# A change to a kernel

A Trainium2 kernel in Tile for eight cores. Each change is traced through the code before it is run; then its result is given, and at the end why.

## The inputs

From the reference program:

~~~python
D_MODEL = 1024
BATCH = 1
SEQ = 256
DEPTH = 2
GLA_HEADS = 4
GLA_KEY = D_MODEL // 2
GLA_VAL = D_MODEL
GLA_DK = GLA_KEY // GLA_HEADS
GLA_DV = GLA_VAL // GLA_HEADS
GLA_GATE_RANK = 16
GLA_TAU = 16.0
GLA_CHUNK = 64
GLA_SPLITS = (GLA_KEY, GLA_KEY, GLA_VAL, GLA_VAL, GLA_GATE_RANK)
GLA_COLS = 2 * GLA_KEY + 2 * GLA_VAL + GLA_GATE_RANK
RWKV_DIM = D_MODEL // 2
RWKV_HEAD = 64
RWKV_HEADS = RWKV_DIM // RWKV_HEAD
RWKV_DECAY_RANK = 64
RWKV_A_RANK = 64
RWKV_G_RANK = 128
RWKV_SPLITS = (RWKV_DIM, RWKV_DECAY_RANK, RWKV_DIM, RWKV_DIM, RWKV_A_RANK, RWKV_G_RANK)
RWKV_COLS = 3 * RWKV_DIM + RWKV_DECAY_RANK + RWKV_A_RANK + RWKV_G_RANK
RWKV_LN_EPS = 64e-5
N_IN = GLA_COLS + RWKV_COLS + 2 * D_MODEL
FFN_DIM = ((8 * D_MODEL // 3 + 255) // 256) * 256
N_EXPERTS = 8
MOE_TOP_K = 2
MOE_FFN = 7 * D_MODEL // 2
N_DENSE = (DEPTH + 1) // 2
N_MOE = DEPTH // 2
NORM_EPS = 1e-6
kernel_name = 'hybrid_gla_rwkv7_moe_adaln'
~~~

The reference program's inputs, by name, type and shape, before any split over the cores:

~~~text
x: bfloat16 [1, 256, 1024]
c: bfloat16 [1, 1024]
w_ada: bfloat16 [2, 1024, 6144]
b_ada: bfloat16 [2, 6144]
ln1_g: bfloat16 [2, 1024]
ln2_g: bfloat16 [2, 1024]
w_in: bfloat16 [2, 1024, 6928]
gla_alpha_up: bfloat16 [2, 16, 512]
gla_alpha_b: bfloat16 [2, 512]
gla_norm_g: bfloat16 [2, 1024]
gla_w_o: bfloat16 [2, 1024, 1024]
rwkv_mu: bfloat16 [2, 1792]
rwkv_w0: bfloat16 [2, 512]
rwkv_w2: bfloat16 [2, 64, 512]
rwkv_a0: bfloat16 [2, 512]
rwkv_a2: bfloat16 [2, 64, 512]
rwkv_g2: bfloat16 [2, 128, 512]
rwkv_k_k: bfloat16 [2, 512]
rwkv_k_a: bfloat16 [2, 512]
rwkv_r_k: bfloat16 [2, 8, 64]
rwkv_lnx_g: bfloat16 [2, 512]
rwkv_lnx_b: bfloat16 [2, 512]
rwkv_w_o: bfloat16 [2, 512, 1024]
w_out: bfloat16 [2, 1024, 1024]
ffn_w1: bfloat16 [1, 1024, 2816]
ffn_w3: bfloat16 [1, 1024, 2816]
ffn_w2: bfloat16 [1, 2816, 1024]
moe_router: bfloat16 [1, 1024, 8]
moe_w1: bfloat16 [1, 8, 1024, 3584]
moe_w3: bfloat16 [1, 8, 1024, 3584]
moe_w2: bfloat16 [1, 8, 3584, 1024]
lnf_g: bfloat16 [1024]
~~~

## The kernel

This version passes the check below. Parts that the changes do not touch are left out, as marked.

~~~python
import math
from concourse import mybir, bass
from concourse.masks import make_identity
from concourse.kernels.custom_comms import mesh
A = mybir.AluOpType
F = mybir.ActivationFunctionType
BF = mybir.dt.bfloat16
F32 = mybir.dt.float32
HF = mybir.dt.float16
X = mybir.AxisListType.X
G8 = [list(range(8))]
ALL = ("core_a", "core_b", "hbm")
KAP = 0.5 * math.exp(-0.5)
NM = 9
H0 = 16
def input_shard_spec():
    s = {}
    for n in ("ln1_g", "ln2_g", "gla_norm_g", "rwkv_w0", "rwkv_a0", "rwkv_k_k", "rwkv_k_a", "rwkv_lnx_g", "rwkv_lnx_b"):
        s[n] = (None, ALL)
    for n in ("rwkv_w2", "rwkv_a2", "rwkv_g2", "gla_w_o", "rwkv_w_o", "w_out", "ffn_w1", "ffn_w3", "ffn_w2"):
        s[n] = (None, None, ALL)
    s["x"] = (None, None, ALL)
# ... lines 23 to 30 left out
def kernel(tc, ins, outs):
    nc = tc.nc
    V, S, P, D, Q = nc.vector, nc.scalar, nc.gpsimd, nc.sync, nc.tensor
# ... lines 34 to 38 left out
    cst = tc.sbuf_pool(name="cst", bufs=1)
# ... lines 40 to 42 left out
    with cst as cst, wts as wts, act as act, psp as psp:
        cnt = [0]
        def ps(tag="ps"):
            cnt[0] += 1
            return psp.tile([128, 512], F32, name=f"ps{cnt[0]}", tag=tag, bufs=5 if tag == "ps" else 3)
        CLS = ((64, "s64", 14), (256, "s256", 2), (512, "s512", 8), (1024, "s1k", 10), (2048, "s2k", 5), (4160, "s4k", 4))
        MCLS = ((64, "m64", 4), (256, "m256", 8), (512, "m512", 18), (1024, "m1k", 15), (1040, "mlam", 2))
        GCLS = ((256, "g256", 4), (512, "g512", 12), (1024, "g1k", 14))
        mix = [None]
        def at(shape, dt, name, bufs=1, cls=CLS):
            n = math.prod(shape[1:]) * (4 if dt == F32 else 2)
            cnt[0] += 1
            for lim, tag, b in cls:
                if n <= lim:
                    return (act if cls is CLS else mix[0]).tile(shape, dt, name=f"{name}_{cnt[0]}", tag=tag, bufs=b)
        def mt(shape, dt, name):
            return at(shape, dt, name, cls=MCLS)
        def gt(shape, dt, name):
            return at(shape, dt, name, cls=GCLS)
        with tc.manual_schedule(engines={mybir.EngineType.Activation, mybir.EngineType.PE, mybir.EngineType.Pool}):
            ident = cst.tile([128, 128], BF, name="ident")
            make_identity(nc, ident[:])
            mhalf = cst.tile([128, 2], F32, name="mhalf")
            V.memset(mhalf[:], -0.5)
            ones_f = cst.tile([128, 64], F32, name="ones_f")
            V.memset(ones_f[:], 1.0)
            identf = cst.tile([128, 128], F32, name="identf")
            V.tensor_copy(identf[:], ident[:])
            ones_b = cst.tile([128, 128], BF, name="ones_b")
            V.memset(ones_b[:], 1.0)
            zb = cst.tile([128, 128], BF, name="zb")
            V.memset(zb[:], 0.0)
            k8 = cst.tile([8, 128], BF, name="k8")
            V.memset(k8[:], 1.0 / 1024.0)
            c64 = cst.tile([64, 64], BF, name="c64")
            V.memset(c64[:], 1.0 / 64.0)
            cen = cst.tile([64, 64], BF, name="cen")
            V.tensor_tensor(out=cen[:], in0=ident[:64, :64], in1=c64[:], op=A.subtract)
            mstr = cst.tile([128, 2, 128], F32, name="mstr")
            minc = cst.tile([128, 2, 128], F32, name="minc")
            mlow = cst.tile([128, 2, 128], F32, name="mlow")
            ustr = cst.tile([128, 128], BF, name="ustr")
            smask = cst.tile([128, 256], F32, name="smask")
            eps6 = cst.tile([128, 1], F32, name="eps6")
            eps5 = cst.tile([128, 1], F32, name="eps5")
            epsl = cst.tile([128, 1], F32, name="epsl")
            iota = cst.tile([128, 256], F32, name="iota")
            pr = cst.tile([8, 8], F32, name="pr")
            prb = cst.tile([8, 8], F32, name="prb")
            sel8 = cst.tile([8, 128], BF, name="sel8")
            ones8 = cst.tile([8, 128], F32, name="ones8")
            oh = cst.tile([8, 1], F32, name="oh")
            V.memset(smask[:], 1.0)
            V.memset(smask[:].rearrange("p (c t) -> p c t", t=64)[:, :, 0:1], 0.0)
            V.memset(eps6[:], 1e-6)
            V.memset(eps5[:], 1e-5)
            V.memset(epsl[:], 64e-5 / 4096.0)
            def late_consts():
                for m, op, cm, st in ((mstr, A.is_gt, -1, 1), (minc, A.is_ge, -1, 1), (mlow, A.is_gt, 1, -1)):
                    P.memset(m[:], 1.0)
                    P.affine_select(out=m[:], in_=m[:], pattern=[[0, 2], [st, 128]], compare_op=op, fill=0.0, base=0, channel_multiplier=cm)
                    if m is mstr:
                        V.tensor_copy(ustr[:], mstr[:, 0, :])
                V.memset(mstr[0:64, :, 64:128], 0.0)
                V.memset(minc[0:64, :, 64:128], 0.0)
# ... lines 108 to 115 left out
            def after(x, y, sync=True):
                c = mybir.DependencyClass.Sync if sync else mybir.DependencyClass.NoSync
                tc.add_manual_dep(x.ins, y.ins.name, mybir.DependencyInfo(c, mybir.DependencyReason.DATA), reason="order")
            xtok = act.tile([128, 2, 128], BF, name="xtok")
            vrs = [cst.tile([128, 128], BF, name=f"vr{i}") for i in range(4)]
# ... lines 121 to 125 left out
            def vload(g, name, src, n, w=128, c0=0, new=True, eng=None):
                if new:
                    row[name] = (g, nrow[g])
                    nrow[g] += n
                r = row[name][1]
                (eng or P).dma_start(out=vrs[g][r:r + n, c0:c0 + w], in_=src)
            def bada(g, l, q, eng):
                vload(g, f"bada{l}", ins["b_ada"][l].rearrange("(s c) -> s c", s=6)[:, bass.ds(q * 128, 128)], 6, eng=eng)
            S.preload_act_table_set("exp_and_others")
            vload(0, "c", ins["c"][0].rearrange("(k p) -> k p", p=128), 8, eng=D)
            D.dma_start(out=xtok[:], in_=ins["x"][0].rearrange("(t p) d -> p t d", p=128))
            bada(0, 0, apid, S)
            vload(0, "ln1", ins["ln1_g"][:, :], 2, eng=S)
            MU = [("rk", [(0, True, 64), (576, True, 64)]), ("vw", [(1088, True, 64), (512, False, 64)]), ("ad", [(1600, False, 64)]),
                  ("gd", [(1664, False, 128)])]
            for nm, parts in MU:
                c0 = 0
# ... lines 143 to 148 left out
            def late_q():
                def add(name, src, w):
                    row[name] = (3, nrow[3])
                    nrow[3] += 2
                    r = row[name][1]
                    queue.append(lambda: (vrs[3][r:r + 2, 0:w], src))
                for nm in ("k_a", "lnx_g", "lnx_b"):
                    add(nm, ins["rwkv_" + nm][:, :], 64)
                add("r_k", ins["rwkv_r_k"][:, 0, :], 64)
                add("alb", ins["gla_alpha_b"][:, :], 128)
                add("gng", ins["gla_norm_g"][:, :], 128)
                add("ln2", ins["ln2_g"][:, :], 128)
            row["bada1"], row["lnf"] = (2, 0), (2, 6)
            nrow[2] = 7
            rtb = cst.tile([128, 8], BF, name="rtb")
            queue = []
            issued = []
            def pump(n, gate=None, depth=4):
                for _ in range(min(n, len(queue))):
                    dst, src = queue.pop(0)()
                    i = D.dma_start(out=dst, in_=src)
                    if issued:
                        after(i, issued[-1], False)
                    if gate is not None:
                        after(i, gate)
                        gate = None
                    if len(issued) >= depth and dst.free_size() > 128:
                        after(i, issued[-depth])
                    issued.append(i)
            wada = [None, None]
            ada_r = {}
            def ada_q(ss):
                def mk(s_):
                    def f():
                        if wada[0] is None:
                            wada[0] = wts.tile([128, 8, 2, 128], BF, name="wada0", tag="moe", bufs=NM)
                        return wada[0][:, :, s_, :], ins["w_ada"][0].rearrange("(k p) c -> p k c", p=128)[:, :, bass.ds(spid * 128 + s_ * 1024, 128)]
                    return f
                queue.extend(mk(s_) for s_ in ss)
            def ada_block_q(l, i, base, n):
                def mk(h):
                    def f():
                        if (l, i) not in ada_r:
                            ada_r[l, i] = wts.tile([128, 8, 128 * n], BF, name=f"wadr{l}{i}", tag="moe", bufs=NM)
                        return ada_r[l, i][:, 4 * h:4 * h + 4, :], ins["w_ada"][l].rearrange("(k p) c -> p k c", p=128)[:, 4 * h:4 * h + 4, bass.ds(spid * 128 * (4 if l == 0 else 6) + base, 128 * n)]
                    return f
                queue.extend([mk(0), mk(1)])
            def small_q():
                queue.append(lambda: (vrs[2][0:6, :], ins["b_ada"][1].rearrange("(s c) -> s c", s=6)[:, bass.ds(spid * 128, 128)]))
                queue.append(lambda: (vrs[2][6:7, :], ins["lnf_g"][:].unsqueeze(0)))
                queue.append(lambda: (rtb[:], ins["moe_router"][0]))
            win = [None, None]
            WCOL = {"k": (64, 3088 + 576, 64, 64), "r": (0, 3088, 64, 64), "wd": (192, 3088 + 512, 0, 64), "v": (128, 3088 + 1088, 64, 64),
# ... lines 202 to 204 left out
            WA = ("k", "r", "wd", "v", "ad", "pa", "gd")
            WB = ("ga", "gb", "pg", "vg", "kg", "q")
            def win_q(l, names):
                def mk(nm, h):
                    def f():
                        if win[l] is None:
                            win[l] = wts.tile([128, 8, 1280], BF, name=f"win{l}", tag="win")
                        d0, s0, mul, w = WCOL[nm]
                        sl = slice(s0, s0 + w) if mul == 0 else bass.ds((spid // 2) * 128 + s0, w) if mul < 0 else bass.ds(spid * mul + s0, w)
                        ks = slice(0, 8) if h is None else slice(4 * h, 4 * h + 4)
                        return win[l][:, ks, d0:d0 + w], ins["w_in"][l].rearrange("(k p) c -> p k c", p=128)[:, ks, sl]
                    return f
                for nm in names:
                    queue.extend([mk(nm, 0), mk(nm, 1)] if l == 1 and WCOL[nm][3] == 128 else [mk(nm, None)])
            lw = [{}, {}]
            LW = {"w2": ([64, 64], lambda l: ins["rwkv_w2"][l]), "a2": ([64, 64], lambda l: ins["rwkv_a2"][l]),
# ... lines 221 to 224 left out
            def lw_q(l, names):
                def mk(nm):
                    def f():
                        shp, src = LW[nm]
                        lw[l][nm] = wts.tile(shp, BF, name=f"{nm}{l}", tag=nm, bufs=1 if nm in ("wo", "rwo", "wout") else 2)
                        return lw[l][nm][:], src(l)
                    return f
                queue.extend(mk(nm) for nm in names)
            MT = [(0, 128), (128, 128), (256, 96)]
            fw = {}
            def ffn_q():
                def one(nm):
                    def f(h):
                        def g():
                            if nm not in fw:
                                fw[nm] = wts.tile([128, 8, 352], BF, name="f" + nm, tag="moe", bufs=NM)
                            return fw[nm][:, 4 * h:4 * h + 4, :], ins["ffn_" + nm][0].rearrange("(k p) c -> p k c", p=128)[:, 4 * h:4 * h + 4, :]
                        return g
                    return [f(0), f(1)]
                def two(j, m0, M):
                    def f():
                        if "w2" not in fw:
                            fw["w2"] = wts.tile([128, 3, 8, 128], BF, name="fw2", tag="moe", bufs=NM)
                        return fw["w2"][:M, j, :, :], ins["ffn_w2"][0].rearrange("(r q) c -> q r c", r=8)[m0:m0 + M]
                    return f
# ... lines 250 to 252 left out
            MSUB = 4
            def moe_src(n, fc, i):
                k0, kn = i * 8 // MSUB, 8 // MSUB
                if n == "w2":
                    src = ins["moe_w2"][0, 0][fc * 512:(fc + 1) * 512, :].rearrange("(f p) c -> p f c", p=128)
                    return slice(k0 // 2, (k0 + kn) // 2), src[:, k0 // 2:(k0 + kn) // 2, :]
                return slice(k0, k0 + kn), ins["moe_" + n][0, 0].rearrange("(k p) c -> p k c", p=128)[:, k0:k0 + kn, fc * 512:(fc + 1) * 512]
            def moe_tile(n, fc):
                shp = [128, 4, 1024] if n == "w2" else [128, 8, 512]
                nmox[0] += 1
                if NM < nmox[0] <= NM + 5:
                    return mox[0].tile(shp, BF, name=f"m{n}{fc}", tag="mox", bufs=5)
                return wts.tile(shp, BF, name=f"m{n}{fc}", tag="moe", bufs=NM)
            def moe_q(fc):
                def mk(n, i):
                    def f():
                        if (n, fc) not in mw:
                            if fc == 2 and n != "w1":
                                t = wts.tile([128, 2, 8, 512], BF, name="mwin", tag="win")
                                mw["w3", fc], mw["w2", fc] = t[:, 0, :, :], t[:, 1, :, :].rearrange("p k c -> p (k c)").rearrange("p (f c) -> p f c", f=4)
                            else:
                                mw[n, fc] = moe_tile(n, fc)[:]
                        sl, src = moe_src(n, fc, i)
                        return mw[n, fc][:, sl, :], src
                    return f
# ... lines 278 to 284 left out
            FREE = len(queue)
# ... lines 286 to 307 left out
            def columns(g):
# ... lines 309 to 311 left out
                vec = cst.tile([128, n], F32, name=f"vec{g}")
                V.tensor_copy(vec[:], pv[:, 0:n])
                hlf = cst.tile([128, n], F32, name=f"hlf{g}")
                V.tensor_scalar(out=hlf[:], in0=vec[:], scalar1=0.5, scalar2=None, op0=A.mult)
                t = {"vec": vec, "hlf": hlf}
                if g & 1:
                    t["omv"] = cst.tile([128, n], F32, name=f"omv{g}")
                    V.tensor_scalar(out=t["omv"][:], in0=vec[:], scalar1=-1.0, scalar2=1.0, op0=A.mult, op1=A.add)
                    t["omh"] = cst.tile([128, n], F32, name=f"omh{g}")
                    V.tensor_scalar(out=t["omh"][:], in0=vec[:], scalar1=-0.5, scalar2=1.0, op0=A.mult, op1=A.add)
                tabs[g] = t
            def vc(name, l=0, n=128, t="vec", a=0):
                g, r = row[name]
                return tabs[g][t][a:n, r + l:r + l + 1]
# ... lines 326 to 331 left out
            rkb = [cst.tile([64, 64], HF, name=f"rkb{l}") for l in range(2)]
            cth = cst.tile([128, 8], F32, name="cth")
            S.activation(out=cth[:], in_=tabs[0]["vec"][:, 0:8], func=F.Tanh, scale=0.5)
            cact = cst.tile([128, 8], HF, name="cact")
            V.scalar_tensor_tensor(out=cact[:], in0=cth[:], scalar=1.0, in1=tabs[0]["hlf"][:, 0:8], op0=A.add, op1=A.mult)
            mod = cst.tile([128, 2, 6], F32, name="mod")
            def adaln_first():
                for s_ in (1, 0):
                    pm = ps()
                    for k in range(8):
                        Q.matmul(pm[:, 0:1], lhsT=wada[0][:, k, s_, :], rhs=cact[:, k:k + 1], start=k == 0, stop=k == 7)
                    V.tensor_scalar(out=mod[:, 0, s_:s_ + 1], in0=pm[:, 0:1], scalar1=vc("bada0", s_), scalar2=None, op0=A.add)
            def adaln_rest(l):
# ... lines 345 to 350 left out
                mo = cst.tile([128, nb], F32, name=f"mo{l}")
                V.tensor_copy(mo[:], pm[:, 0:nb])
                moA = cst.tile([128, 8, nb], F32, name=f"moA{l}")
# ... lines 354 to 357 left out
            gp = cst.tile([128, 4], F32, name="gp")
            gh = cst.tile([128, 4], F32, name="gh")
            def gains(l, i):
                s_, nm = ((1, "ln1"), (4, "ln2"))[i]
                V.scalar_tensor_tensor(out=gp[:, 2 * l + i:2 * l + i + 1], in0=mod[:, l, s_:s_ + 1], scalar=1.0, in1=vc(nm, l), op0=A.add, op1=A.mult)
            def gate_half(l):
                V.tensor_scalar(out=gh[:, 2 * l:2 * l + 1], in0=mod[:, l, 2:3], scalar1=0.5, scalar2=None, op0=A.mult)
            LN_SET, EXP_SET = "natural_log_exp_and_others", "exp_and_others"
            def allgather(dst, src, pat, sizes=None, stream=None):
                mesh.tile_mesh_allgather_device(tc, dst, src, pat, sizes, replica_groups=G8, stream=stream)
            NW = 19
# ... lines 369 to 387 left out
            hT = [act.tile([128, 8, 272], HF, name="hT")] * 2
            for h in hT[:1]:
                V.memset(h[:, :, H0 - 1:H0], 0.0)
            def normed(l, which, nw=NW):
                i = 2 * l + which
                rs = rstd(xT_cur[0], f"{l}{which}", nw)
                xg = at([128, 256], F32, "xg", 2)
                P.tensor_scalar(out=xg[:], in0=xT_cur[0][:], scalar1=gp[:, i:i + 1], scalar2=None, op0=A.mult)
                xs = at([128, 256], F32, "xs", 2)
                V.tensor_tensor(out=xs[:], in0=xg[:], in1=rs[:], op=A.mult)
                hm = at([128, 256], HF, "hm", 2)
                sh = mod[:, l, 3 * which:3 * which + 1]
                V.tensor_scalar(out=hm[:], in0=xs[:], scalar1=sh, scalar2=None, op0=A.add)
                return xs, hm, sh
            xT_cur = [xT]
            wz = cst.tile([128, 256], BF, name="wz")
            V.memset(wz[:], 0.0)
            def warm(n):
                p = ps()
                for _ in range(n):
                    Q.matmul(p[:, 0:256], lhsT=ident[:], rhs=wz[:], start=True, stop=True)
            ts = lambda j: slice(j * 128, (j + 1) * 128)
            def halves(t):
                return t.rearrange("p (j t) -> p j t", j=2)
            def chunks(t):
                return t.rearrange("p (c t) -> p c t", t=64)
            rtf = cst.tile([128, 8], F32, name="rtf")
            shb = cst.tile([128, 128], F32, name="shb")
            shA = cst.tile([128, 8], F32, name="shA")
            shr = cst.tile([128, 8], F32, name="shr")
            def shift_terms():
                V.tensor_copy(rtf[:], rtb[:])
                V.tensor_scalar(out=shb[:], in0=mod[:, 1, 3:4].to_broadcast([128, 128]), scalar1=1.0, scalar2=None, op0=A.mult)
                allgather(shA[:].unsqueeze(2), shb[:, 0:1], "R p f -> S p R f")
                psr = ps()
                Q.matmul(psr[:, 0:8], lhsT=shb[:], rhs=rtf[:], start=True, stop=True)
                V.tensor_copy(shr[:], psr[:, 0:8])
            def mixer(l):
# ... lines 426 to 432 left out
                def proj(c0, M):
                    p = ps()
                    first = None
                    for k in range(8):
                        i = Q.matmul(p[:M, 0:257], lhsT=w[:, k, c0:c0 + M], rhs=h[:, k, H0 - 1:H0 + 256], start=k == 0, stop=k == 7)
                        first = first or i
                    return p, first
                def gproj(p, a_, c0):
                    for k in range(8):
                        i = Q.matmul(p[:, a_ * 256:a_ * 256 + 256], lhsT=w[:, k, c0:c0 + 128], rhs=h[:, k, H0:H0 + 256], start=k == 0, stop=k == 7)
                    return i
                def shift_tmp(p, nm, M):
                    t = mt([128, 256], F32, "shtmp")
                    S.activation(out=t[:M], in_=p[:M, 1:257], func=F.Identity, scale=vc("mu" + nm, l, M, "omv"))
                    return t
                def shifted(o, p, t, nm, a, b):
                    V.scalar_tensor_tensor(out=o, in0=p[a:b, 0:256], scalar=vc("mu" + nm, l, b, "vec", a), in1=t[a:b, :], op0=A.mult, op1=A.add)
# ... lines 450 to 474 left out
                p_gab = ps("pg")
# ... lines 476 to 517 left out
                AR = mt([64, 2, 2, 128], BF, "AR")
                def seg(ap):
                    return ap.rearrange("p (j c) t -> p j c t", j=2)
                def arv(a_):
                    return AR[:, :, a_, :].rearrange("p j (c t) -> p j c t", c=2)
# ... lines 523 to 534 left out
                pz2 = ps("pg")
# ... lines 536 to 538 left out
                p_g = ps("pg")
# ... lines 540 to 545 left out
                Y = mt([128, 2, 128], HF, "Y")
# ... lines 547 to 571 left out
                G = {}
                def g1():
                    V.scalar_tensor_tensor(out=sil[:], in0=thp[:], scalar=1.0, in1=p_g[:, 0:256], op0=A.add, op1=A.mult)
                    lz = gt([128, 256], F32, "lz")
                    S.activation(out=lz[:], in_=ez[:], func=F.Ln, bias=1.0)
                    la = gt([128, 256], F32, "la")
                    P.tensor_tensor(out=la[:], in0=mnz[:], in1=lz[:], op=A.subtract)
                    bc = gt([128, 256], F32, "bc")
                    V.tensor_tensor_scan(out=bc[:], data0=smask[:], data1=la[:], initial=0.0, op0=A.mult, op1=A.add)
                    G["bc"] = bc
# ... lines 582 to 595 left out
                    pat = ps("pg")
# ... lines 597 to 600 left out
                    pvk = ps("pg")
# ... lines 602 to 625 left out
                def g5():
                    sqo = gt([128, 256], BF, "sqo")
                    pO = ps("pg")
                    for j in range(2):
                        Q.matmul(pO[:, ts(j)], lhsT=G["vk"][:, j, :], rhs=G["att"][:, j, :], start=True, stop=False)
                        for hf_ in range(2):
                            n = 2 * j + hf_
                            if n:
                                Q.matmul(pO[:, n * 64:n * 64 + 64], lhsT=G[n][:], rhs=G["qe"][:, n * 64:n * 64 + 64], start=False, stop=hf_ == 1)
                    G["pO"], G["sqo"] = pO, sqo
                def g5b():
                    pO, sqo = G["pO"], G["sqo"]
                    S.activation(out=sqo[:], in_=pO[:, 0:256], func=F.Square)
                    po1 = ps("pg")
                    Q.matmul(po1[0:1, 0:256], lhsT=ones_b[:, 0:1], rhs=sqo[:], start=True, stop=True)
                    sso = gt([1, 256], BF, "sso")
                    V.tensor_copy(sso[:], po1[0:1, 0:256])
                    sso8 = gt([8, 256], BF, "sso8")
                    allgather(sso8[:], sso[:], "R p f -> S (R p) f")
                    og = gt([128, 256], F32, "og")
                    V.scalar_tensor_tensor(out=og[:], in0=pO[:, 0:256], scalar=vc("gng", l, 128, "hlf"), in1=sil[:], op0=A.mult, op1=A.mult)
                    G.update(og=og, sso8=sso8)
                def g6():
                    warm(12)
                    po2 = ps("pg")
# ... lines 651 to 665 left out
                E = {}
                def e1():
                    pg_ = ps()
                    Q.matmul(pg_[:64, 0:256], lhsT=d["g2"][:], rhs=sg[:], start=True, stop=True)
                    E["gT"] = mt([64, 256], F32, "gT")
                    S.activation(out=E["gT"][:], in_=pg_[:64, 0:256], func=F.Copy)
                    pbk = ps()
                    for j in range(2):
                        Q.matmul(pbk[:, j * 128:j * 128 + 64], lhsT=bbar[:, ts(j)], rhs=ident[:64, :64], start=True, stop=True)
                        Q.matmul(pbk[:, j * 128 + 64:j * 128 + 128], lhsT=kbar[:, ts(j)], rhs=ident[:64, :64], start=True, stop=True)
                    BK = mt([128, 2, 2, 64], HF, "BK")
                    S.activation(out=BK[:].rearrange("p j a t -> p (j a t)"), in_=pbk[:, 0:256], func=F.Copy)
                    E["BK"] = BK
                def e2():
                    pA2 = ps()
                    for j in range(2):
                        Q.matmul(pA2[:, ts(j)], lhsT=bh[:, ts(j)], rhs=AR[:, j, 1, :], start=True, stop=True)
                        Q.matmul(pA2[:, 256 + j * 128:384 + j * 128], lhsT=kh[:, ts(j)], rhs=AR[:, j, 1, :], start=True, stop=True)
                    E["RbT"] = mt([128, 2, 128], HF, "RbT")
                    V.tensor_tensor(out=E["RbT"][:], in0=halves(pA2[:, 0:256]), in1=minc[:], op=A.mult)
                    E["RkT"] = mt([128, 2, 128], HF, "RkT")
                    V.tensor_tensor(out=E["RkT"][:], in0=halves(pA2[:, 256:512]), in1=minc[:], op=A.mult)
                def e3():
                    pbn = ps()
                    Q.matmul(pbn[:64, 0:256], lhsT=rkb[l][:], rhs=rkk[:], start=True, stop=True)
                    bon = mt([64, 256], F32, "bon")
                    V.tensor_tensor(out=bon[:], in0=pbn[:64, 0:256], in1=vb, op=A.mult)
                    E["bl"] = mt([64, 256], F32, "bl")
                    P.tensor_scalar(out=E["bl"][:], in0=bon[:], scalar1=vc("lnx_b", l, 64), scalar2=None, op0=A.add)
                def e0():
                    V.tensor_tensor(out=AkT[:], in0=halves(pK[:, 0:256]), in1=mstr[:], op=A.mult)
                    pR = ps()
                    for j in range(2):
                        Q.matmul(pR[:, j * 128:j * 128 + 64], lhsT=AR[:, j, 0, :], rhs=ident[:64, :64], start=True, stop=True)
                        Q.matmul(pR[:, j * 128 + 64:j * 128 + 128], lhsT=AkT[:, j, :], rhs=Vc[:, j, :], start=True, stop=True)
                    R = mt([128, 256], HF, "R")
                    S.activation(out=R[:], in_=pR[:, 0:256], func=F.Copy)
                    E["R"] = R
                def e6():
                    S.activation(out=thg[:], in_=gdT[:], func=F.Tanh, scale=0.5)
                    S.activation(out=thp[:], in_=p_g[:, 0:256], func=F.Tanh, scale=0.5)
                    S.preload_act_table_set(LN_SET)
                    P.tensor_scalar(out=sg[:], in0=thg[:], scalar1=0.5, scalar2=0.5, op0=A.mult, op1=A.add)
                def e7():
                    S.activation(out=vgT[:], in_=p_g[:, 256:512], func=F.Copy)
                    if l == 0:
                        pump(N0W)
                rkk = mt([64, 256], HF, "rkk")
                def e5():
                    shifted(rT[:], p_rk, t, "rk", 0, 64)
                    V.tensor_tensor(out=arv(1), in0=seg(chunks(rT[:])), in1=seg(Lam), op=A.mult)
                    P.tensor_tensor(out=rkk[:], in0=rT[:], in1=kp[:], op=A.mult)
                YX = [(Y, Xm)]
# ... lines 719 to 732 left out
                def apply(i):
                    pr_ = ps()
                    for j in range(2):
                        Q.matmul(pr_[:, ts(j)], lhsT=YX[i][0][:, j, :], rhs=E["R"][:, ts(j)], start=True, stop=True)
                    Rn = mt([128, 256], HF, "R")
                    V.tensor_tensor(out=Rn[:], in0=pr_[:, 0:256], in1=E["R"][:], op=A.add)
                    E["R"] = Rn
# ... lines 740 to 776 left out
                R = E["R"]
# ... lines 778 to 783 left out
                for n in (0, 2, 1):
# ... lines 785 to 787 left out
                    Q.matmul(pe, lhsT=BK[sl, j, 0, :], rhs=Rv[sl, j, 1, :], start=True, stop=False)
                    Q.matmul(pe, lhsT=BK[sl, j, 1, :], rhs=Vc[sl, j, :], start=False, stop=True)
                    if n:
                        Q.matmul(pH[n % 2][:64, j * 128 + 64:j * 128 + 128], lhsT=Rv[sl, j, 0, :], rhs=BK[sl, j, 0, :], start=True, stop=True)
# ... lines 792 to 813 left out
                for j in range(2):
                    Q.matmul(pY[:64, ts(j)], lhsT=Rv[:, j, 1, :], rhs=RbT[:, j, :], start=True, stop=False)
                    Q.matmul(pY[:64, ts(j)], lhsT=Vc[:, j, :], rhs=RkT[:, j, :], start=False, stop=False)
                    for hf_ in range(2):
                        n = 2 * j + hf_
                        if n:
                            Q.matmul(pY[:64, n * 64:n * 64 + 64], lhsT=Sb[n][:], rhs=Qm[:, j, hf_ * 64:hf_ * 64 + 64], start=False, stop=hf_ == 1)
                g5()
                g5b()
# ... lines 823 to 825 left out
                lnv = mt([64, 256], F32, "lnv")
                S.activation(out=lnv[:], in_=pvr[:64, 0:256], func=F.Ln, bias=epsl[:64, 0:1])
                rsd = mt([64, 256], F32, "rsd")
                S.activation(out=rsd[:], in_=lnv[:], func=F.Exp, scale=-0.5)
                y1 = mt([64, 256], F32, "y1")
                V.scalar_tensor_tensor(out=y1[:], in0=pY[:64, 0:256], scalar=vc("lnx_g", l, 64), in1=rsd[:], op0=A.mult, op1=A.mult)
# ... lines 832 to 838 left out
                uaA = G["uaA"]
                pump(N1 if l == 0 else 2 * MSUB, None, 2)
                pyb = ps()
                for k in range(4):
# ... lines 843 to 862 left out
            def ffn(l):
                _, hm, _ = normed(l, 1)
                h = hT[1]
                allgather(h[:, :, H0:H0 + 256], hm[:], "R p f -> S p R f")
                S.preload_act_table_set(EXP_SET)
                acs = []
                first = None
                for j, (m0, M) in enumerate(MT):
# ... lines 871 to 875 left out
                    if j == 0:
                        pump(N2, None, 2)
                    th = at([128, 256], F32, "fth", 2)
                    S.activation(out=th[:M], in_=p1[:M, 0:256], func=F.Tanh, scale=0.5)
                    u = at([128, 256], F32, "fu", 2)
                    V.scalar_tensor_tensor(out=u[:M], in0=th[:M], scalar=1.0, in1=p1[:M, 0:256], op0=A.add, op1=A.mult)
# ... lines 882 to 890 left out
                gate_half(1)
                pump(N4, None, 2)
                warm(8)
                p = ps()
                for j, (m0, M) in enumerate(MT):
                    for k in range(8):
                        Q.matmul(p[:, 0:256], lhsT=fw["w2"][:M, j, k, :], rhs=acs[j][:M, k, :], start=j == 0 and k == 0, stop=j == 2 and k == 7)
                xn = at([128, 256], F32, "xT", 2)
                V.scalar_tensor_tensor(out=xn[:], in0=p[:, 0:256], scalar=mod[:, l, 5:6], in1=xT_cur[0][:], op0=A.mult, op1=A.add)
                xT_cur[0] = xn
            W = 256
            def moe(l):
                i3 = 2 * l + 1
                sq = at([128, 256], BF, "sq", 2)
                S.activation(out=sq[:], in_=xT_cur[0][:], func=F.Square)
                S.preload_act_table_set(LN_SET)
                xg = at([128, 256], F32, "xg", 2)
                V.tensor_scalar(out=xg[:], in0=xT_cur[0][:], scalar1=gp[:, i3:i3 + 1], scalar2=None, op0=A.mult)
                hm = at([128, 256], HF, "hm", 2)
                V.tensor_copy(hm[:], xg[:])
                pl = ps()
                for t in range(2):
                    Q.matmul(pl[:, 16 + t:17 + t], lhsT=sq[:, t * 128:(t + 1) * 128], rhs=ones_b[:, 0:1], start=True, stop=True)
                for t in range(2):
                    Q.matmul(pl[:, t * 8:(t + 1) * 8], lhsT=xg[:, t * 128:(t + 1) * 128], rhs=rtf[:], start=True, stop=True)
                lgp = at([128, 26], F32, "lgp")
                V.tensor_copy(lgp[:, 18:26], shr[:])
                V.tensor_copy(lgp[:, 0:18], pl[:, 0:18])
                lgA = at([128, 8, 26], F32, "lgA")
                allgather(lgA[:], lgp[:], "R p f -> S p R f")
                pt = ps()
                for t in range(2):
                    Q.matmul(pt[:, t * 128:(t + 1) * 128], lhsT=hm[:, t * 128:(t + 1) * 128], rhs=ident[:], start=True, stop=True)
                hk = at([128, 2, 128], HF, "hk")
                V.tensor_copy(hk[:].rearrange("p t d -> p (t d)"), pt[:, 0:256])
                hkA = at([128, 8, 256], HF, "hkA")
                allgather(hkA[:], hk[:].rearrange("p t d -> p (t d)"), "R p f -> S p R f", None, "b")
                pb = [ps() for _ in range(4)]
                def clear(b_):
                    S.activation(out=halves(b_[:]), in_=wz[:].unsqueeze(1).to_broadcast([128, 2, 256]), func=F.Copy)
                clear(pb[0])
                clear(pb[1])
                warm(8)
                lgr = at([128, 26], F32, "lgr")
                V.tensor_reduce(out=lgr[:], in_=lgA[:].rearrange("p r e -> p e r"), axis=X, op=A.add)
                lnm = at([128, 2], F32, "lnm")
                S.activation(out=lnm[:], in_=lgr[:, 16:18], func=F.Ln, scale=1.0 / 1024.0, bias=eps6[:, 0:1])
                rst = at([128, 2], F32, "rst")
                S.activation(out=rst[:], in_=lnm[:], func=F.Exp, scale=-0.5)
                lg = at([128, 16], F32, "lg")
                mx = at([128, 2, 8], F32, "mx")
                for t in range(2):
                    V.scalar_tensor_tensor(out=lg[:, t * 8:(t + 1) * 8], in0=lgr[:, t * 8:(t + 1) * 8], scalar=rst[:, t:t + 1], in1=lgr[:, 18:26], op0=A.mult, op1=A.add)
                    V.max(out=mx[:, t, :], in_=lg[:, t * 8:(t + 1) * 8])
                le = at([128, 2], F32, "le")
                V.tensor_copy(le[:], lg[:].rearrange("p (t e) -> p t e", t=2)[:, :, bass.ds(vpid, 1)].rearrange("p t o -> p (t o)"))
# ... lines 947 to 952 left out
                V.tensor_tensor(out=sel[:], in0=le[:], in1=m2, op=A.is_ge)
                selb = at([128, 2], BF, "selb")
                V.tensor_copy(selb[:], sel[:])
                pp0, pp1 = ps("pg"), ps("pg")
                Q.matmul(pp0[:, 0:1], lhsT=ustr[:], rhs=selb[:, 0:1], start=True, stop=True)
                Q.matmul(pp1[:, 0:1], lhsT=ones_b[:], rhs=selb[:, 0:1], start=True, stop=False)
                Q.matmul(pp1[:, 0:1], lhsT=ustr[:], rhs=selb[:, 1:2], start=False, stop=True)
                pos = at([128, 2], F32, "pos")
                V.tensor_copy(pos[:, 0:1], pp0[:, 0:1])
                V.tensor_copy(pos[:, 1:2], pp1[:, 0:1])
                pc = ps("pg")
                for t in range(2):
                    Q.matmul(pc[0:1, 0:1], lhsT=selb[:, t:t + 1], rhs=ones_b[:, 0:1], start=t == 0, stop=t == 1)
                cn = at([1, 1], mybir.dt.int32, "cn")
                V.tensor_scalar(out=cn[:], in0=pc[0:1, 0:1], scalar1=1.0, scalar2=float(W), op0=A.max, op1=A.min)
                nreg = nc.values_load(cn[0:1, 0:1], engines=[mybir.EngineType.PE], min_val=1, max_val=W)
                sreg = Q.shape_register(0)
                Q.move_shape([sreg], [[(1, nreg)]])
                selr = at([128, 2], F32, "selr")
                V.tensor_tensor(out=selr[:], in0=sel[:], in1=rst[:], op=A.mult)
                Pm = at([128, 2, 256], HF, "Pm")
                for t in range(2):
                    V.tensor_scalar(out=Pm[:, t, :], in0=iota[:], scalar1=pos[:, t:t + 1], scalar2=selr[:, t:t + 1], op0=A.is_equal, op1=A.mult)
                ee = at([128, 2, 2], F32, "ee")
                S.activation(out=ee[:], in_=dd[:], func=F.Exp)
                S.preload_act_table_set(EXP_SET)
                clear(pb[2])
                clear(pb[3])
                den = at([128, 2], F32, "den")
                V.tensor_scalar(out=den[:], in0=ee[:, 0, :], scalar1=1.0, scalar2=None, op0=A.add)
                V.reciprocal(out=den[:], in_=den[:])
# ... lines 984 to 986 left out
                PW = at([128, 2, 256], BF, "PW")
                for t in range(2):
                    V.tensor_scalar(out=PW[:, t, :], in0=iota[:], scalar1=pos[:, t:t + 1], scalar2=cmb[:, t:t + 1], op0=A.is_equal, op1=A.mult)
                heT = at([128, 8, W], BF, "heT")
                for q4 in range(4):
                    pg = ps("pg")
                    for kk in range(2):
                        k = q4 * 2 + kk
                        for t in range(2):
                            i = Q.matmul(pg[:, kk * W:(kk + 1) * W], lhsT=hkA[:, k, t * 128:(t + 1) * 128], rhs=Pm[:, t, :], start=t == 0, stop=t == 1)
                    for kk in range(2):
                        k = q4 * 2 + kk
                        if kk == 0:
                            S.activation(out=heT[:, k, :], in_=pg[:, kk * W:(kk + 1) * W], func=F.Identity, bias=shA[:, k:k + 1])
                        else:
                            V.tensor_scalar(out=heT[:, k, :], in0=pg[:, kk * W:(kk + 1) * W], scalar1=shA[:, k:k + 1], scalar2=None, op0=A.add)
                pump(len(queue), i)
                ppt = ps("pg")
                for st in range(2):
                    for t in range(2):
                        Q.matmul(ppt[:, st * 256 + t * 128:st * 256 + (t + 1) * 128], lhsT=PW[:, t, st * 128:(st + 1) * 128], rhs=ident[:], start=True, stop=True)
                PT = at([128, 2, 256], BF, "PT")
                V.tensor_copy(PT[:], halves(ppt[:]))
                py = [ps("pg"), ps("pg"), ps("pg"), ps()]
                for b_ in py:
                    clear(b_)
                prev = None
                def down(prev):
                    fc, acs, wt2 = prev
                    order = [(ft, m) for ft in range(4) for m in range(8)] if fc < 6 else [(ft, m) for m in range(8) for ft in range(4)]
                    for ft, m in order:
                        Q.matmul(py[m // 2][:, (m % 2) * W:(m % 2) * W + W].shape_from_register(sreg), lhsT=wt2[:, ft, m * 128:(m + 1) * 128],
                                 rhs=acs[ft // 2][:, ft % 2, :].shape_from_register(sreg), start=fc == 0 and ft == 0 and m % 2 == 0, stop=fc == 6 and ft == 3 and m % 2 == 1)
                for fc in range(7):
                    wt1, wt3, wt2 = mw["w1", fc], mw["w3", fc], mw["w2", fc]
                    acs = []
                    for hh in range(2):
                        p1, p3 = pb[2 * hh], pb[2 * hh + 1]
                        for pp, wt in ((p1, wt1), (p3, wt3)):
                            for f2 in range(2):
                                ft = 2 * hh + f2
                                for k in range(8):
                                    Q.matmul(pp[:, f2 * W:(f2 + 1) * W].shape_from_register(sreg), lhsT=wt[:, k, ft * 128:(ft + 1) * 128],
                                             rhs=heT[:, k, :].shape_from_register(sreg), start=k == 0, stop=k == 7)
                        th = at([128, 512], F32, "mth")
                        S.activation(out=th[:], in_=p1[:], func=F.Tanh, scale=0.5)
                        u = at([128, 512], F32, "mu_")
                        V.scalar_tensor_tensor(out=u[:], in0=th[:], scalar=1.0, in1=p1[:], op0=A.add, op1=A.mult)
# ... lines 1035 to 1043 left out
                part = at([128, 8, 256], HF, "part")
                for q4 in range(4):
                    dst = yT[:, 2 * q4:2 * q4 + 2, :].rearrange("p m s -> p (m s)")
                    if q4 % 2 == 0:
                        S.activation(out=dst, in_=py[q4][:], func=F.Copy)
                    else:
                        V.tensor_copy(dst, py[q4][:])
                for q4 in range(4):
                    ptr = ps()
                    for st in range(2):
                        for mm in range(2):
                            Q.matmul(ptr[:, st * 256 + mm * 128:st * 256 + (mm + 1) * 128], lhsT=yT[:, 2 * q4 + mm, st * 128:(st + 1) * 128], rhs=ident[:], start=True, stop=True)
                    dst, src = ysb[:, :, q4 * 256:(q4 + 1) * 256], halves(ptr[:])
                    if q4 % 2 == 0:
                        S.activation(out=dst, in_=src, func=F.Copy)
                    else:
                        V.tensor_copy(dst, src)
                for q2 in range(4):
                    po = ps("pg")
                    for mm in range(2):
                        m = 2 * q2 + mm
# ... lines 1065 to 1088 left out
            mox[0] = moxpool.__enter__()
            pump(10, None, 2)
            moe(1)
            moxpool.__exit__(None, None, None)
            xf = xT_cur[0]
            yf = at([128, 256], HF, "yf")
            V.tensor_scalar(out=yf[:], in0=xf[:], scalar1=vc("lnf", 0), scalar2=None, op0=A.mult)
            sqf = at([128, 256], BF, "sqf")
            S.activation(out=sqf[:], in_=xf[:], func=F.Square)
            S.preload_act_table_set(LN_SET)
            pf, psf = ps(), ps()
            for t in range(2):
                Q.matmul(pf[:, t * 128:(t + 1) * 128], lhsT=yf[:, t * 128:(t + 1) * 128], rhs=ident[:], start=True, stop=True)
            for t in range(2):
                Q.matmul(psf[:, t:t + 1], lhsT=sqf[:, t * 128:(t + 1) * 128], rhs=ones_b[:, 0:1], start=True, stop=True)
            yk = at([128, 130], F32, "yk")
            V.tensor_copy(yk[:, 0:128].bitcast(HF), pf[:, 0:256])
            V.tensor_copy(yk[:, 128:130], psf[:, 0:2])
            ykA = at([128, 8, 130], F32, "ykA")
            allgather(ykA[:], yk[:], "R p f -> S p R f")
            sfs = at([128, 2], F32, "sfs")
            V.tensor_reduce(out=sfs[:], in_=ykA[:, :, 128:130].rearrange("p r t -> p t r"), axis=X, op=A.add)
            lnf_ = at([128, 2], F32, "lnf")
            S.activation(out=lnf_[:], in_=sfs[:], func=F.Ln, scale=1.0 / 1024.0, bias=eps6[:, 0:1])
            rf = at([128, 2], F32, "rf")
            S.activation(out=rf[:], in_=lnf_[:], func=F.Exp, scale=-0.5)
            for t in range(2):
                ob = at([128, 1024], BF, "ob")
                src = ykA[:, :, t * 64:(t + 1) * 64].bitcast(HF)
                dst = ob[:].rearrange("p (r d) -> p r d", r=8)
                if t == 0:
                    V.tensor_scalar(out=dst, in0=src, scalar1=rf[:, t:t + 1], scalar2=None, op0=A.mult)
                else:
                    S.activation(out=dst[:, 0:4, :], in_=src[:, 0:4, :], func=F.Copy, scale=rf[:, t:t + 1])
                    V.tensor_scalar(out=dst[:, 4:8, :], in0=src[:, 4:8, :], scalar1=rf[:, t:t + 1], scalar2=None, op0=A.mult)
                (D if t == 0 else S).dma_start(out=out[0, t * 128:(t + 1) * 128, :], in_=ob[:])
~~~

## The check

Each version is built for the chip and then run in the instruction-level simulator with its race detector on. The run must end, and the outputs must be finite and agree with the reference within bounds. A version can fail by a data race, a semaphore race, a deadlock, NaN or inf, wrong values, a read of memory that it has not written, or a refusal by the build. The simulator fills memory that was never written with NaN and refuses most reads of bytes that still belong to an earlier tile. Tile gives a tile its slot at its first write; tiles of one tag take their slots in the order in which the code first writes them, while other ready work may be reordered; a deadlock over slots is found when the kernel is built.

## Change 1, to the kernel above

~~~diff
--- before.py
+++ after.py
@@ -72,6 +72,8 @@
             V.memset(ones_b[:], 1.0)
             zb = cst.tile([128, 128], BF, name="zb")
             V.memset(zb[:], 0.0)
+            k128 = cst.tile([128, 1], BF, name="k128")
+            V.memset(k128[:], 1.0 / 1024.0)
             k8 = cst.tile([8, 128], BF, name="k8")
             V.memset(k8[:], 1.0 / 1024.0)
             c64 = cst.tile([64, 64], BF, name="c64")
@@ -903,19 +905,20 @@
                 i3 = 2 * l + 1
                 sq = at([128, 256], BF, "sq", 2)
                 S.activation(out=sq[:], in_=xT_cur[0][:], func=F.Square)
-                S.preload_act_table_set(LN_SET)
+                S.preload_act_table_set(EXP_SET)
                 xg = at([128, 256], F32, "xg", 2)
                 V.tensor_scalar(out=xg[:], in0=xT_cur[0][:], scalar1=gp[:, i3:i3 + 1], scalar2=None, op0=A.mult)
                 hm = at([128, 256], HF, "hm", 2)
                 V.tensor_copy(hm[:], xg[:])
                 pl = ps()
                 for t in range(2):
-                    Q.matmul(pl[:, 16 + t:17 + t], lhsT=sq[:, t * 128:(t + 1) * 128], rhs=ones_b[:, 0:1], start=True, stop=True)
+                    Q.matmul(pl[:, 16 + t:17 + t], lhsT=sq[:, t * 128:(t + 1) * 128], rhs=k128[:], start=True, stop=True)
                 for t in range(2):
                     Q.matmul(pl[:, t * 8:(t + 1) * 8], lhsT=xg[:, t * 128:(t + 1) * 128], rhs=rtf[:], start=True, stop=True)
                 lgp = at([128, 26], F32, "lgp")
                 V.tensor_copy(lgp[:, 18:26], shr[:])
-                V.tensor_copy(lgp[:, 0:18], pl[:, 0:18])
+                V.tensor_scalar(out=lgp[:, 16:18], in0=pl[:, 16:18], scalar1=1e-6 / 8.0, scalar2=None, op0=A.add)
+                V.tensor_copy(lgp[:, 0:16], pl[:, 0:16])
                 lgA = at([128, 8, 26], F32, "lgA")
                 allgather(lgA[:], lgp[:], "R p f -> S p R f")
                 pt = ps()
@@ -933,10 +936,8 @@
                 warm(8)
                 lgr = at([128, 26], F32, "lgr")
                 V.tensor_reduce(out=lgr[:], in_=lgA[:].rearrange("p r e -> p e r"), axis=X, op=A.add)
-                lnm = at([128, 2], F32, "lnm")
-                S.activation(out=lnm[:], in_=lgr[:, 16:18], func=F.Ln, scale=1.0 / 1024.0, bias=eps6[:, 0:1])
                 rst = at([128, 2], F32, "rst")
-                S.activation(out=rst[:], in_=lnm[:], func=F.Exp, scale=-0.5)
+                P.tensor_tensor(out=rst[:], in0=lgr[:, 16:18], in1=mhalf[:], op=A.pow)
                 lg = at([128, 16], F32, "lg")
                 mx = at([128, 2, 8], F32, "mx")
                 for t in range(2):
@@ -970,12 +971,11 @@
                 Q.move_shape([sreg], [[(1, nreg)]])
                 selr = at([128, 2], F32, "selr")
                 V.tensor_tensor(out=selr[:], in0=sel[:], in1=rst[:], op=A.mult)
-                Pm = at([128, 2, 256], HF, "Pm")
+                Pm = at([128, 2, 256], BF, "Pm")
                 for t in range(2):
                     V.tensor_scalar(out=Pm[:, t, :], in0=iota[:], scalar1=pos[:, t:t + 1], scalar2=selr[:, t:t + 1], op0=A.is_equal, op1=A.mult)
                 ee = at([128, 2, 2], F32, "ee")
                 S.activation(out=ee[:], in_=dd[:], func=F.Exp)
-                S.preload_act_table_set(EXP_SET)
                 clear(pb[2])
                 clear(pb[3])
                 den = at([128, 2], F32, "den")
@@ -993,14 +993,16 @@
                     for kk in range(2):
                         k = q4 * 2 + kk
                         for t in range(2):
-                            i = Q.matmul(pg[:, kk * W:(kk + 1) * W], lhsT=hkA[:, k, t * 128:(t + 1) * 128], rhs=Pm[:, t, :], start=t == 0, stop=t == 1)
+                            i = Q.matmul(pg[:, kk * W:(kk + 1) * W].shape_from_register(sreg), lhsT=hkA[:, k, t * 128:(t + 1) * 128], rhs=Pm[:, t, :].shape_from_register(sreg),
+                                         start=t == 0, stop=t == 1)
+                            if k == 0 and t == 0:
+                                pump(len(queue), i)
                     for kk in range(2):
                         k = q4 * 2 + kk
                         if kk == 0:
                             S.activation(out=heT[:, k, :], in_=pg[:, kk * W:(kk + 1) * W], func=F.Identity, bias=shA[:, k:k + 1])
                         else:
                             V.tensor_scalar(out=heT[:, k, :], in0=pg[:, kk * W:(kk + 1) * W], scalar1=shA[:, k:k + 1], scalar2=None, op0=A.add)
-                pump(len(queue), i)
                 ppt = ps("pg")
                 for st in range(2):
                     for t in range(2):
@@ -1095,23 +1097,20 @@
             V.tensor_scalar(out=yf[:], in0=xf[:], scalar1=vc("lnf", 0), scalar2=None, op0=A.mult)
             sqf = at([128, 256], BF, "sqf")
             S.activation(out=sqf[:], in_=xf[:], func=F.Square)
-            S.preload_act_table_set(LN_SET)
             pf, psf = ps(), ps()
             for t in range(2):
                 Q.matmul(pf[:, t * 128:(t + 1) * 128], lhsT=yf[:, t * 128:(t + 1) * 128], rhs=ident[:], start=True, stop=True)
             for t in range(2):
-                Q.matmul(psf[:, t:t + 1], lhsT=sqf[:, t * 128:(t + 1) * 128], rhs=ones_b[:, 0:1], start=True, stop=True)
+                Q.matmul(psf[:, t:t + 1], lhsT=sqf[:, t * 128:(t + 1) * 128], rhs=k128[:], start=True, stop=True)
             yk = at([128, 130], F32, "yk")
             V.tensor_copy(yk[:, 0:128].bitcast(HF), pf[:, 0:256])
-            V.tensor_copy(yk[:, 128:130], psf[:, 0:2])
+            V.tensor_scalar(out=yk[:, 128:130], in0=psf[:, 0:2], scalar1=1e-6 / 8.0, scalar2=None, op0=A.add)
             ykA = at([128, 8, 130], F32, "ykA")
             allgather(ykA[:], yk[:], "R p f -> S p R f")
             sfs = at([128, 2], F32, "sfs")
             V.tensor_reduce(out=sfs[:], in_=ykA[:, :, 128:130].rearrange("p r t -> p t r"), axis=X, op=A.add)
-            lnf_ = at([128, 2], F32, "lnf")
-            S.activation(out=lnf_[:], in_=sfs[:], func=F.Ln, scale=1.0 / 1024.0, bias=eps6[:, 0:1])
             rf = at([128, 2], F32, "rf")
-            S.activation(out=rf[:], in_=lnf_[:], func=F.Exp, scale=-0.5)
+            P.tensor_tensor(out=rf[:], in0=sfs[:], in1=mhalf[:], op=A.pow)
             for t in range(2):
                 ob = at([128, 1024], BF, "ob")
                 src = ykA[:, :, t * 64:(t + 1) * 64].bitcast(HF)
~~~

### Trace

1. The hunks in order.
 - Constants: new `k128` [128, 1] BF in `cst`, 2 bytes per partition, filled with 1/1024.
 - `moe` head: the preloaded table set becomes `EXP_SET`. The sum-of-squares matmuls into `pl[:, 16:18]` take `k128` as rhs. `lgp` is filled by three writes instead of two.
 - `rst`: the Ln/Exp pair and tile `lnm` go. A Pool `pow` with `mhalf` takes their place.
 - `Pm`: HF becomes BF. The later `EXP_SET` preload goes.
 - Gather matmuls into `pg`: output and rhs get `.shape_from_register(sreg)`. `pump(len(queue), i)` moves to just after the first matmul.
 - Tail: `LN_SET` preload removed, `k128` as rhs, eps added into `yk[:, 128:130]`, `lnf_` removed, `rf` by Pool `pow`.

2. `k128`. `V.memset(k128[:], 1.0 / 1024.0)` writes all 128 partitions before any use. 1/1024 is a power of two, so bf16 holds it exactly. lhsT `sq[:, 128 columns]` is BF [128, 128] and rhs is [128, 1], giving a [128, 1] output as `ones_b[:, 0:1]` did. Closed.

3. Does the scale and eps arithmetic still give mean square plus 1e-6? Each core's column holds (its sum of squares)/1024 plus 1e-6/8. `V.tensor_reduce(... axis=X, op=A.add)` over `p r e -> p e r` adds eight ranks, so eps totals 8 × 1.25e-7 = 1e-6. The old form was Ln(sum/1024 + 1e-6), then exp(-0.5·). The new one raises the same quantity to -0.5. The tail does the same with `sfs`. The values agree.

4. Is `lgp` [128, 26] fully written before `allgather(lgA[:], lgp[:], ...)`? Columns 18:26 come from `shr`, 16:18 from the new `tensor_scalar`, and 0:16 from `tensor_copy(lgp[:, 0:16], pl[:, 0:16])`. That is 8 + 2 + 16 = 26. `pl` columns 0:8 and 8:16 are written for t = 0 and 1, and 16 and 17 by the `k128` matmuls. Each is one matmul with start and stop, so clearing written-bits in the bank loses no data. `yk` likewise: 128 columns through the HF bitcast of 256 values, then 2 more. Closed.

5. Can Pool do `P.tensor_tensor(out=rst[:], in0=lgr[:, 16:18], in1=mhalf[:], op=A.pow)`? The Trainium skill bars GPSIMD from PSUM. Here `lgr[:, 16:18]`, `sfs`, `mhalf`, `rst` and `rf` are all SBUF, F32, [128, 2]. `V.memset(mhalf[:], -0.5)` writes the second input at the start. The producer `lgr` is on Vector, the consumer on Pool, and the readers of `rst` on Vector; Tile tracks these SBUF dependencies and makes their waits. Pool is under manual schedule, so the instruction stands in written order among Pool's own instructions. The base is at least 1e-6, so no NaN arises. The skill does not say how pow is implemented; no fault follows from the printed lines.

6. Activation tables. After `S.preload_act_table_set(EXP_SET)` in `moe` the Scalar engine runs Copy clears, `F.Exp` on `dd`, Identity with bias, and `F.Tanh`. Exp and Tanh are both in `exp_and_others`, and the cheap functions are in every set. `F.Ln` is gone from both places, so removing the `LN_SET` preload leaves only Square and Copy after it. `lnm` and `lnf_` have no other printed readers.

7. `Pm` BF against `hkA` HF in one matmul: both are 2-byte types. `wada` (BF) with `cact` (HF) already forms the same mixture in `adaln_first`. The value `selr` is rounded to 8 significant bits, a relative error up to about 2^-9, and the result goes to `heT`, itself BF. `hkA` is unchanged. No gross error.

8. `pump` moved. At q4 = 0, kk = 0, t = 0, `i` is the first gather matmul, so `pump(len(queue), i)` issues all remaining weight DMAs once; `if k == 0 and t == 0` is false on the other 15 matmuls. `after(i, gate)` points from an already issued matmul to a DMA, so no backward edge exists. DMAs waiting for "moe" slots sit on the `D` queue, and the matmuls that free those slots are on PE and do not wait on later weight DMAs. All `mw` entries still exist before `mw["w1", fc]` is read. Closed.

9. The register shape. `nreg = nc.values_load(cn[...], engines=[PE], min_val=1, max_val=W)` and `Q.move_shape([sreg], [[(1, nreg)]])` precede the gather on the PE queue, so the register is set in time. Output and rhs take the same shape: step 1, count nreg. nreg is the number of tokens routed to this core's expert, out of 256. With top 2 of 8 experts the eight counts average 256 × 2/8 = 64. Take nreg = 64.

10. Which columns of `pg` does the gather now write? For q4 = 0: kk = 0 writes `pg[:, 0:64]` twice (t = 0 start, t = 1 accumulate), and kk = 1 writes `pg[:, 256:320]`. Columns 64:256 and 320:512 get no write. Before the change each matmul wrote all 256 columns, with `Pm` zero at column positions past the count.

11. Who reads `pg`? `S.activation(out=heT[:, k, :], in_=pg[:, kk * W:(kk + 1) * W], func=F.Identity, ...)` reads columns 0:256, and `V.tensor_scalar(out=heT[:, k, :], in0=pg[:, kk * W:(kk + 1) * W], ...)` reads 256:512. Neither has the register shape. For nreg = 64 each reads 192 columns that this tile never received.

12. Does anything fill the rest first? `pb[0]` to `pb[3]` get `clear(...)`, a Scalar write of all 512 columns, before their register-shaped matmuls, and `p1[:]` is then read whole. `py` gets `for b_ in py: clear(b_)` and is read whole as well. For `pg = ps("pg")` in the gather loop there is no clear; the first write is the shortened matmul. `start=True` clears written-bits over the bank but, as the Trainium skill states for PSUM, only bits and not data, so it does not count as a write of those bytes.

13. What lies in those columns? The tag "pg" has three slots. `pp0`, `pp1` and `pc` rotate through them just before, and each wrote one column. q4 = 0 to 2 take those three slots and q4 = 3 returns to the slot of q4 = 0. The other columns hold bytes of mixer tiles such as `pO`. They therefore belong to an earlier tile, and the simulator refuses such a read.

14. Could the stale columns be harmless? `heT[:, k, :].shape_from_register(sreg)` reads only the first nreg columns afterwards, so values would not change in the result. That defence concerns the numbers; the read at the `heT` evacuation itself happens earlier and covers all 256 columns. It is legal only if nreg = 256 on every core, which the routing counts exclude: their total is near 512 over eight cores, not 2048.

15. Weighing. The arithmetic, table sets, Pool `pow`, `pump` move and mixed dtypes all closed. The one fault is the full-width read of `pg` after a write of nreg columns with no prior clear. It occurs on every schedule, first at q4 = 0. The forecast is a refused read of another tile's leftover PSUM data. The remaining doubt is whether the simulator counts a register-shaped write as covering the full static pattern.

Verdict before the run: it reads memory that it has not written, or goes out of bounds (chance of passing: 12 in 100).

### Result

The version read memory that it had not written, or went out of bounds.

~~~text
concourse.bass_interp.WorkerFailure: Worker process crashed during simulation: 2 (exit code 1), 3 (exit code 1), 4 (exit code 1), 5 (exit code 1), 6 (exit code 1), 7 (exit code 1)
Worker 2 raised RuntimeError: Attempt to read data for psum tensor ps439_2122 (id: 157) accessed memory that's potentially conflicting with
- ps377_1836 (line 47, id: 137)
(The other workers' errors are in this exception's `raised`, and on stderr.)
~~~

## Trying a fix

Steps 10 to 13 already found this. ps439_2122 is the `pg` being evacuated into `heT`; ps377_1836, allocated at line 47 in `ps`, is the earlier tile whose bytes remain. A repair must fill all 512 columns before the shortened matmuls, as `pb` and `py` do.

~~~diff
--- before.py
+++ after.py
@@ -991,4 +991,5 @@
                 for q4 in range(4):
                     pg = ps("pg")
+                    clear(pg)
                     for kk in range(2):
                         k = q4 * 2 + kk
~~~

`clear(pg)` makes zeros the first write of all 512 columns, so both evacuations read owned, finite bytes; `start=True` later clears only bits. Scalar now waits for a free "pg" slot, whose readers come earlier in its own order or on Vector, so no cycle appears, and no space is added. The remaining risk is a later fault hidden so far, such as the bf16 `Pm` rounding or the Pool `pow`; both look small. Chance of passing: 88 in 100.

The patched version passed the check.

The pass, not run on a chip, confirms that defined bytes in `pg` were what the check wanted; `clear(pg)` is the only line added. It ends the refused read and keeps the short matmuls, but the gather now waits for Scalar's clears. By the printed readers of `heT` the columns used hold the same values with or without it, so the patch only quiets the check. The try's "must fill all 512 columns" is too strong: clearing only the columns beyond `nreg`, or evacuating only `nreg` columns of each half, would also serve by the code, though either needs the count on the engine that does it, and `values_load` gives it to PE alone. No other place needs mending in the printed lines.

## Why change 1 failed

The rule that decides the case is the check's own: most reads of bytes that still belong to an earlier tile are refused, and a write shortened by a register does not cover the rest of its static pattern.

In the starting kernel the same full-width reads were safe, because the gather matmuls wrote all 256 columns of each half of `pg`.

The printed readers of `heT` take only the first `nreg` columns, and each moving column yields its own output column. Stale values would not reach the result, so by the code only the checker objects; not run on a chip.

The trace in hindsight. The forecast was right. Steps 10 to 13 decided it, and they hold.

Step 7 is false in one number: "a relative error up to about 2^-9". With 8 significant bits the spacing above 1 is 2^-7, so rounding to nearest errs by up to 2^-8; its conclusion stands. Step 6 misplaces one instruction: in the tail the Square stands before the removed `LN_SET` preload, so of the two only the Copy comes after it; its conclusion stands too.

Step 5's "the readers of `rst` on Vector" holds for the printed lines, but omitted lines lie among them. Step 8's claim about slots also leans on omitted queue code.

The first result settles step 15's doubt: a register-shaped write does not count as covering the full pattern. The patched version passed with the rest of the change in place, so no second fault was hidden from this check. The runs do not separately settle the chip's behaviour.

To carry over. When a matmul's output is cut to a runtime count, check that every later read of that PSUM tile either stays within the columns written or comes after some other write, such as a clear, of the columns that the matmul no longer writes.
